# A change to a kernel

A Trainium2 kernel in Tile for eight cores. Each change is traced through the code before it is run; then its result is given, and at the end why.

## The inputs

From the reference program:

~~~python
D_MODEL = 2048
BATCH = 1
SEQ = 1024
DEPTH = 1
N_MIXERS = 3
EXPAND = 2
D_INNER = EXPAND * D_MODEL
CHUNK = 128
A_GROUPS = 8
A_GROUP_DIM = D_INNER // A_GROUPS
B_GROUPS = 8
B_GROUP_DIM = D_INNER // B_GROUPS
POOL_WINDOWS = (2, 4, 8, 16)
C_GROUPS = len(POOL_WINDOWS)
C_GROUP_DIM = D_INNER // C_GROUPS
EPS = 1e-6
kernel_name = "hybrid_gmlp_fnet_pool_encoder"
_drawn_inputs = setup_float32
def setup_float32(seed: int = 0) -> dict:
    key = jax.random.key(0)
    ks = jax.random.split(key, 20)
    na, nb, nc = _layers_of_kind(0), _layers_of_kind(1), _layers_of_kind(2)
    f32 = jnp.float32
    nrm = lambda k, shape, s: jax.random.normal(k, shape, f32) * s
    din = D_MODEL ** -0.5
    dout = D_INNER ** -0.5
    return {
        "x": jax.random.normal(ks[0], (BATCH, SEQ, D_MODEL), f32),
        "a_norm": 1.0 + nrm(ks[1], (na, D_MODEL), 0.05),
        "a_w_in": nrm(ks[2], (na, D_MODEL, 3 * D_INNER), din),
        "a_v_gain": 1.0 + nrm(ks[3], (na, D_INNER), 0.05),
        "a_w_s": nrm(ks[4], (na, A_GROUPS, CHUNK, CHUNK), 0.5 * CHUNK ** -0.5),
        "a_b_s": 1.0 + nrm(ks[5], (na, A_GROUPS, CHUNK), 0.1),
        "a_w_out": nrm(ks[6], (na, D_INNER, D_MODEL), dout),
        "b_norm": 1.0 + nrm(ks[7], (nb, D_MODEL), 0.05),
        "b_w_in": nrm(ks[8], (nb, D_MODEL, 2 * D_INNER), din),
        "b_w_mix": nrm(ks[9], (nb, B_GROUPS, B_GROUP_DIM, B_GROUP_DIM), B_GROUP_DIM ** -0.5),
        "b_w_out": nrm(ks[10], (nb, D_INNER, D_MODEL), dout),
        "c_norm": 1.0 + nrm(ks[11], (nc, D_MODEL), 0.05),
        "c_w_in": nrm(ks[12], (nc, D_MODEL, 2 * D_INNER), din),
        "c_w_mix": nrm(ks[13], (nc, C_GROUPS, C_GROUP_DIM, C_GROUP_DIM), C_GROUP_DIM ** -0.5),
        "c_scale": 1.0 + nrm(ks[14], (nc, D_INNER), 0.1),
        "c_w_out": nrm(ks[15], (nc, D_INNER, D_MODEL), dout),
        "final_norm": 1.0 + nrm(ks[16], (D_MODEL,), 0.05),
    }
def setup_float32(seed=0):
    import zlib
    import numpy as np
    out = dict(_drawn_inputs(seed))
    spreads = {}
    factors = {'a_v_gain': 6.355}
    for name, (base, spread) in spreads.items():
        noise = np.random.default_rng([zlib.crc32(name.encode()), seed]).standard_normal(out[name].shape)
        drawn = base * np.exp(spread * noise) if base else spread * noise
        out[name] = __import__('jax').numpy.asarray(drawn.astype(out[name].dtype))
    for name, factor in factors.items():
        out[name] = (out[name] * factor).astype(out[name].dtype)
    return out
def setup_inputs():
    return {k: jnp.asarray(v).astype(jnp.bfloat16) for k, v in setup_float32(0).items()}
~~~

## The kernel

This version passes the check below.

~~~python
import concourse.tile as tile
from contextlib import ExitStack
from concourse import bass, mybir
from concourse.masks import make_identity
BF = mybir.dt.bfloat16
F32 = mybir.dt.float32
I32 = mybir.dt.int32
ACT = mybir.ActivationFunctionType
ALU = mybir.AluOpType
ENG = mybir.EngineType
GROUP = [list(range(8))]
EPS = 1e-6
D, S, CI, K = 2048, 1024, 4096, 16
G = 512
WARM = 18
OWN = 3
LATE = 5
BLOCKS = [(0, 512), (512, 256), (768, 128), (896, 128)]
def input_shard_spec():
    c8 = ("core_a", "core_b", "hbm")
    return {
        "a_w_out": (None, None, c8),
        "a_w_s": (None, c8, None, None),
        "a_b_s": (None, c8, None),
        "a_v_gain": (None, c8),
        "final_norm": (c8,),
    }
def kernel(tc: tile.TileContext, ins: dict, outs: list) -> None:
    nc = tc.nc
    x, w_in, w_out = ins["x"], ins["a_w_in"], ins["a_w_out"]
    out = outs[0]
    xr = x[0]
    w3 = w_in[0].rearrange("(k p) c -> p k c", p=128)
    with ExitStack() as st:
        const = st.enter_context(tc.tile_pool(name="const", bufs=1))
        wp = st.enter_context(tc.tile_pool(name="wp", bufs=1))
        xin = st.enter_context(tc.tile_pool(name="xin", bufs=4))
        work = st.enter_context(tc.tile_pool(name="work", bufs=2))
        dram = st.enter_context(tc.tile_pool(name="dram", bufs=1, space=bass.MemoryType.DRAM))
        small = st.enter_context(tc.tile_pool(name="small", bufs=4))
        pm = st.enter_context(tc.tile_pool(name="pm", bufs=4, space=bass.MemoryType.PSUM))
        pa = st.enter_context(tc.tile_pool(name="pa", bufs=4, space=bass.MemoryType.PSUM))
        st.enter_context(tc.manual_schedule(engines={ENG.PE, ENG.SP, ENG.Activation, ENG.DVE, ENG.Pool}))
        def aux(shape, dt, name):
            return pa.tile(shape, dt, name=name, tag="aux")
        gr = const.tile([16, 128], BF, name="gr")
        vpid = nc.vector.partition_id()
        wv = wp.tile([128, K, G], BF, name="wv", tag="wv")
        def load_wv(k0, k1):
            return nc.sync.dma_start(out=wv[:, k0:k1, :], in_=w3[:, k0:k1, bass.ds(pid * G + CI, G)])
        xa = xin.tile([128, 2084], BF, name="xa", tag="xt")
        xb = xin.tile([128, 2084], BF, name="xb", tag="xt")
        own_x = {(0, 0): xa[:, 0:512], (0, 1): xa[:, 512:1024], (1, 1): xa[:, 1024:1536], (1, 0): xa[:, 1536:2048],
                 (2, 0): xb[:, 0:512], (2, 1): xb[:, 512:1024]}
        nc.sync.dma_start(out=own_x[0, 0], in_=xr[0:128, 0:512])
        nc.scalar.dma_start(out=xa[:, 512:1536].rearrange("p (n c) -> p n c", n=2), in_=xr[0:256, 512:1024].rearrange("(n p) c -> p n c", p=128))
        nc.scalar.dma_start(out=gr[:], in_=ins["a_norm"][0].rearrange("(k p) -> k p", p=128))
        nc.scalar.dma_start(out=own_x[1, 0], in_=xr[128:256, 0:512])
        pid = nc.sync.partition_id()
        quarter = nc.sync.snap(pid % 4)
        pieces = [const.tile([128, 512], BF, name=f"xp{i}") for i in range(4)]
        def load_piece(i):
            if i == 0:
                src = xr[0:OWN * 128, bass.ds(pid * 128 + 1024, 128)].rearrange("(c p) f -> p c f", p=128)
                return nc.sync.dma_start(out=pieces[0][:, 0:OWN * 128].rearrange("p (c f) -> p c f", f=128), in_=src)
            if i == 1:
                return nc.sync.dma_start(out=pieces[1][:, 0:256], in_=xr[384:512, bass.ds(pid * 256, 256)])
            return nc.sync.dma_start(out=pieces[i][:], in_=xr[bass.ds((pid // 4) * 128 + 256 * i, 128), bass.ds(quarter * 512, 512)])
        def after(load, name):
            tc.add_manual_dep(load.ins, name, mybir.DependencyInfo(mybir.DependencyClass.Sync, mybir.DependencyReason.DATA), reason="behind the broadcast")
        load_wv(0, 2)
        nc.sync.dma_start(out=xb[:, 0:1024], in_=xr[256:384, 0:1024])
        load_wv(2, 4)
        load_piece(0)
        load_wv(4, 6)
        load_wv(6, 8)
        load_wv(8, 10)
        load_piece(1)
        ident = const.tile([128, 128], BF, name="ident")
        make_identity(nc, ident[:])
        mhalf = const.tile([128, 8], F32, name="mhalf")
        nc.gpsimd.memset(mhalf[:], -0.5)
        def rsq(o, i):
            nc.vector.tensor_scalar(o, i, EPS, None, ALU.add)
            nc.gpsimd.tensor_tensor(o, o, mhalf[0:o.shape[0], 0:o.shape[1]], ALU.pow)
        hx = const.tile([128, 8, 16, 65], I32, name="hx")
        lands = [hx[:, c, 8:16, :] for c in range(OWN)]
        lands.append(hx[:, 3].rearrange("p (r t) f -> p r (t f)", t=2))
        lands += [hx[:, c:c + 2].rearrange("p c (q t) f -> p (c q) (t f)", t=4) for c in (4, 6)]
        vg = const.tile([128, 8, G], BF, name="vg")
        ssq = const.tile([128, 8], F32, name="ssq")
        rs = const.tile([128, 8], F32, name="rs")
        ho = [const.tile([128, t, 65], I32, name=f"ho{i}") for i, t in enumerate([1] * OWN + [2, 4, 4])]
        for t in ho[OWN:]:
            nc.gpsimd.memset(t[:, 1:, 64], 0)
        def h_of(k, c, n=1):
            t = hx[:, c, k, 0:64] if n == 1 else hx[:, c:c + n, k, 0:64]
            return t.bitcast(BF)
        def square(xt, w, o):
            jk = work.tile([128, 1024], BF, name="jk", tag="jk", bufs=1)
            nc.scalar.activation(jk[:, 0:w], xt, ACT.Square, scale=float(D) ** -0.5, accum_out=o.bitcast(F32))
        gk = const.tile([128, 16], F32, name="gk")
        gp = const.tile([128, 7], F32, name="gp")
        def turn(xt, n):
            tp = aux([128, 4, 128], BF, "tp")
            for k in range(n):
                nc.tensor.transpose(tp[:, k, :], xt[:, k * 128:(k + 1) * 128], ident[:])
            return tp
        def land(tp, o, g):
            n = g.shape[1]
            nc.vector.tensor_tensor(o[:, :, 0:64].bitcast(BF), tp[:, 0:n], g.unsqueeze(2).to_broadcast([128, n, 128]), ALU.mult)
        def land_act(tp, o, g):
            for k in range(g.shape[1]):
                nc.scalar.activation(o[:, k, 0:64].bitcast(BF), tp[:, k, :], ACT.Copy, scale=g[:, k:k + 1])
        def own(n, q, to=land):
            to(turn(own_x[n, q], 4), hx[:, n, q * 4:q * 4 + 4], gk[:, q * 4:q * 4 + 4])
        def mm_v(pv, n, k0, k1):
            for k in range(k0, k1):
                nc.tensor.matmul(pv[:], h_of(k, n), wv[:, k, :], start=(k == 0), stop=(k == K - 1))
        def end_v(pv, n):
            nc.scalar.activation(vg[:, n, :], pv[:], ACT.Gelu_apprx_tanh, scale=rs[:, n:n + 1])
            j2 = work.tile([128, G], BF, name="j2", tag="us", bufs=3)
            nc.scalar.activation(j2[:], vg[:, n, :], ACT.Square, scale=float(CI) ** -0.5, accum_out=ssq[:, n:n + 1])
        warm = pm.tile([128, G], F32, name="mm")
        pvs = [pm.tile([128, G], F32, name="mm") for n in range(OWN)]
        tiny = const.tile([128, 1], F32, name="tiny")
        nc.scalar.activation(tiny[:], mhalf[:, 0:1], ACT.Gelu_apprx_tanh)
        for i in range(WARM):
            nc.tensor.matmul(warm[:, 0:128], ident[:], ident[:], start=True, stop=True)
        def send(i):
            inc = cc.remote_dma_broadcast_einops(lands[i], ho[i][:].rearrange("p t f -> p (t f)"), remote_sem=cc.sems[i], repeat="R p f -> S p R f")
            cc.wait_inc(cc.sems[i], inc, acquire=[lands[i]])
            return cc.last_trigger.ins.name
        def piece(i):
            n = 2 if i == 1 else 4
            o = ho[OWN + i - 1]
            square(pieces[i][:, 0:n * 128], n * 128, o[:, 0, 64:65])
            land(turn(pieces[i], n), o, gp[:, n - 1:2 * n - 1])
            return send(OWN + i - 1)
        def take(c0, c1, first, step):
            s2 = small.tile([128, c1 - c0], F32, name="s2")
            nc.vector.tensor_reduce(s2[:], hx[:, c0:c1, first:16:step, 64].bitcast(F32), mybir.AxisListType.X, ALU.add)
            rsq(rs[:, c0:c1], s2[:])
        rd = dram.tile([8, 128], F32, name="rd")
        R = const.tile([128, 8, 128], F32, name="R")
        def spread(n0, n1):
            nc.sync.dma_start(out=rd[n0:n1, :].rearrange("n p -> p n"), in_=rs[:, n0:n1])
            nc.sync.dma_start(out=R[:, n0:n1, :], in_=rd[n0:n1, :].unsqueeze(0).to_broadcast([128, n1 - n0, 128]))
        def v_whole(n):
            pv = pm.tile([128, G], F32, name="mm")
            mm_v(pv, n, 0, K)
            end_v(pv, n)
        with tc.collective(replica_groups=GROUP, shared_outs=lands, sems=len(lands)) as cc:
            tp0 = turn(own_x[0, 0], 4)
            tg = aux([128, 1024], BF, "tg")
            nc.tensor.transpose(tg[:, 0:16], gr[:], ident[0:16, 0:16])
            nc.vector.tensor_copy(gk[:], tg[:, 0:16])
            land(tp0, hx[:, 0, 0:4], gk[:, 0:4])
            own(0, 1, land_act)
            own(1, 0)
            nc.vector.tensor_copy(gp[:, 0:1], gk[:, bass.ds(vpid + 8, 1)])
            nc.vector.tensor_copy(gp[:, 1:3], gk[:, bass.ds(vpid * 2, 2)])
            nc.vector.tensor_copy(gp[:, 3:7], gk[:, bass.ds((vpid % 4) * 4, 4)])
            own(1, 1)
            for n in range(2):
                mm_v(pvs[n], n, 0, 2)
            own(2, 0)
            own(2, 1, land_act)
            for n in range(2):
                mm_v(pvs[n], n, 2, 4)
            tp, sent = turn(pieces[0], OWN), []
            for c in range(OWN):
                square(pieces[0][:, c * 128:(c + 1) * 128], 128, ho[c][:, 0, 64:65])
                nc.vector.tensor_scalar(ho[c][:, 0, 0:64].bitcast(BF), tp[:, c, :], gp[:, 0:1], None, ALU.mult)
                sent.append(send(c))
            for k in (10, 12, 14):
                after(load_wv(k, k + 2), sent[0])
            mm_v(pvs[2], 2, 0, 4)
            for k in (4, 6):
                for n in range(OWN):
                    mm_v(pvs[n], n, k, k + 2)
                if k == 4:
                    piece(1)
            for i in range(2, 4):
                after(load_piece(i), sent[0])
            for n in range(OWN):
                square([xa[:, 0:1024], xa[:, 1024:2048], xb[:, 0:1024]][n], 1024, hx[:, n, 7, 64:65])
            take(0, OWN, 7, 1)
            for k in range(8, 16, 2):
                for n in range(OWN):
                    mm_v(pvs[n], n, k, k + 2)
                    if k == 14 and n == 1:
                        piece(2)
            for n in range(OWN):
                end_v(pvs[n], n)
            take(3, 4, 0, 2)
            pv = pm.tile([128, G], F32, name="mm")
            mm_v(pv, 3, 0, 8)
            piece(3)
            mm_v(pv, 3, 8, K)
            end_v(pv, 3)
            take(4, 6, 0, 4)
            spread(0, 6)
        vr = const.tile([4, 128], BF, name="vr")
        nc.sync.dma_start(out=vr[:], in_=ins["a_v_gain"][0].rearrange("(k p) -> k p", p=128))
        wsr = const.tile([128, 128], BF, name="wsr")
        nc.sync.dma_start(out=wsr[:], in_=ins["a_w_s"][0, 0])
        bb = const.tile([128, 128], BF, name="bb")
        nc.sync.dma_start(out=bb[:], in_=ins["a_b_s"][0, 0:1, :].to_broadcast([128, 128]))
        wu = wp.tile([128, K, G], BF, name="wu")
        wg = wp.tile([128, K, G], BF, name="wg")
        nc.sync.dma_start(out=wu[:, 0:8, :], in_=w3[:, 0:8, bass.ds(pid * G, G)])
        take(6, 8, 0, 4)
        spread(6, 8)
        nc.sync.dma_start(out=wu[:, 8:16, :], in_=w3[:, 8:16, bass.ds(pid * G, G)])
        for k in range(0, K, 8):
            nc.sync.dma_start(out=wg[:, k:k + 8, :], in_=w3[:, k:k + 8, bass.ds(pid * G + 2 * CI, G)])
        fn = const.tile([128, 256], BF, name="fn")
        nc.sync.dma_start(out=fn[:], in_=ins["final_norm"][:].unsqueeze(0).to_broadcast([128, 256]))
        xc = wp.tile([128, 8, 256], BF, name="xc")
        nc.sync.dma_start(out=xc[:], in_=xr[:, bass.ds(pid * 256, 256)].rearrange("(n p) c -> p n c", p=128))
        wo = wp.tile([128, 32, 256], BF, name="wo")
        nc.sync.dma_start(out=wo[:], in_=w_out[0].rearrange("(k p) c -> p k c", p=128))
        def norm(n):
            t = hx[:, n, :, 0:64].bitcast(BF)
            nc.vector.tensor_tensor(t, t, R[:, n, :].unsqueeze(1).to_broadcast([128, K, 128]), ALU.mult)
        vgh = const.tile([128, 4], F32, name="vgh")
        wsT = const.tile([128, 128], BF, name="wsT")
        bh = const.tile([128, 128], F32, name="bh")
        for n in range(4, 8):
            v_whole(n)
            if n == 4:
                for i in range(4):
                    norm(i)
            if n == 6:
                norm(4)
                norm(5)
        every = const.tile([128, 8, 8], F32, name="every")
        rv = const.tile([128, 8], F32, name="rv")
        wsn = const.tile([128, 8, 128], BF, name="wsn")
        def small_consts():
            tg2 = aux([128, 1024], BF, "tg2")
            nc.tensor.transpose(tg2[:, 0:4], vr[:], ident[0:4, 0:4])
            nc.tensor.transpose(tg2[:, 128:256], wsr[:], ident[:])
            nc.vector.tensor_scalar(vgh[:], tg2[:, 0:4], 0.5, None, ALU.mult)
            nc.vector.tensor_copy(wsT[:], tg2[:, 128:256])
            nc.vector.tensor_scalar(bh[:], bb[:], 0.5, None, ALU.mult)
        def send_stats():
            with tc.collective(replica_groups=GROUP, shared_outs=[every[:]], sems=1) as cc:
                inc = cc.remote_dma_broadcast_einops(every[:], ssq[:], remote_sem=cc.sems[0], repeat="R p f -> S p R f")
                cc.wait_inc(cc.sems[0], inc, acquire=[every[:]])
        def take_stats():
            nc.vector.tensor_reduce(rv[:], every[:].rearrange("p r n -> p n r"), mybir.AxisListType.X, ALU.add)
            rsq(rv[:], rv[:])
            for n in range(8):
                nc.vector.tensor_scalar(wsn[:, n, :], wsT[:], rv[:, n:n + 1], None, ALU.mult)
        ya_of = {}
        def ya(b):
            if b not in ya_of:
                if b == 0:
                    ya_of[0] = wp.tile([128, 8, 4, 512], BF, name="ya0", tag="ya")
                elif b == 1:
                    ya_of[1] = wp.tile([128, 8, 4, 256], BF, name="ya1", tag="wv")
                else:
                    t = wp.tile([128, 2, 8, 4, 128], BF, name="ya23", tag="ya")
                    ya_of[2], ya_of[3] = t[:, 0], t[:, 1]
            return ya_of[b]
        def moving(k, t0, T):
            return h_of(k, t0 // 128, T // 128)
        def block(b, extra=None, then=None):
            t0, T = BLOCKS[b]
            yT = work.tile([128, 4, 512], BF, name="yT", tag="yT", bufs=1)
            def up(j):
                pu = pm.tile([128, G], F32, name="mm")
                for k in range(K):
                    nc.tensor.matmul(pu[:, 0:T], wu[:, k, j * 128:(j + 1) * 128], moving(k, t0, T), start=(k == 0), stop=(k == K - 1))
                us = work.tile([128, T], BF, name="us", tag="us", bufs=3)
                nc.scalar.activation(us[:], pu[:, 0:T], ACT.Gelu_apprx_tanh)
                return us
            def gate(j, us):
                pg = pm.tile([128, G], F32, name="mm")
                for k in range(K):
                    nc.tensor.matmul(pg[:, 0:T], wg[:, k, j * 128:(j + 1) * 128], moving(k, t0, T), start=(k == 0), stop=(k == K - 1))
                th = work.tile([128, T], F32, name="th", tag="th")
                nc.scalar.activation(th[:], pg[:, 0:T], ACT.Tanh, scale=0.5)
                gt = work.tile([128, T], BF, name="gt", tag="gt")
                nc.vector.scalar_tensor_tensor(gt[:], th[:], 1.0, pg[:, 0:T], ALU.add, ALU.mult)
                nc.vector.tensor_tensor(yT[:, j, 0:T], us[:], gt[:], ALU.mult)
            def spatial(j):
                pS = aux([128, G], F32, "pS")
                for c in range(T // 128):
                    n = t0 // 128 + c
                    nc.tensor.matmul(pS[:, c * 128:(c + 1) * 128], vg[:, n, j * 128:(j + 1) * 128], wsn[:, n, :], start=True, stop=True)
                t1 = work.tile([128, T], BF, name="t1", tag="t1", bufs=4)
                nc.vector.scalar_tensor_tensor(t1[:].rearrange("p (c q) -> p c q", q=128), pS[:, 0:T].rearrange("p (c q) -> p c q", q=128),
                                               vgh[:, j:j + 1], bh[:].unsqueeze(1).to_broadcast([128, T // 128, 128]), ALU.mult, ALU.add)
                return t1
            def close(j, t1):
                nc.vector.tensor_tensor(yT[:, j, 0:T], yT[:, j, 0:T], t1[:], ALU.mult)
            def step(j):
                us = up(j)
                t1 = spatial(j)
                gate(j, us)
                close(j, t1)
            if b == 0:
                us = up(0)
                send_stats()
                small_consts()
                gate(0, us)
                norm(6)
                us = up(1)
                take_stats()
                gate(1, us)
                norm(7)
                us = up(2)
                t1s = [spatial(j) for j in range(4)]
                gate(2, us)
                for j in range(3):
                    close(j, t1s[j])
            else:
                step(0)
                step(1)
                if extra:
                    extra()
                step(2)
            g = ya(b)
            late = [slots for n in range(LATE, 8) for slots in results(n)] if then else []
            with tc.collective(replica_groups=GROUP, shared_outs=[g] + late, sems=6 if then else 1) as cc:
                if b == 0:
                    us = up(3)
                    gate(3, us)
                    close(3, t1s[3])
                else:
                    step(3)
                inc = cc.remote_dma_broadcast_einops(g, yT[:, :, 0:T], remote_sem=cc.sems[0], repeat="R p j t -> S p R j t")
                cc.wait_inc(cc.sems[0], inc, acquire=[g])
                if then:
                    then(cc)
        oas = {}
        def results(n):
            if n < 7:
                oa = xin.tile([128, 1042], I32, name="oa", tag="xt")
            else:
                oa = xin.tile([128, 1050], I32, name="oa7", bufs=1)
            parts, w0, col = [], 0, 0
            for c in [128] if n == 7 else [128, 128] if n in (5, 6) else [256]:
                f = c // 2
                both = oa[:, w0 + 1:w0 + 9 + 8 * f].rearrange("p (r f) -> p r f", f=f + 1)
                parts.append((col, c, both[:, :, 0:f], both))
                w0, col = w0 + 9 + 8 * f, col + c
            if n == 7:
                for i, (c, w1) in enumerate([(80, w0 + 17), (48, w0 + 337)]):
                    data = oa[:, w1:w1 + 4 * c].rearrange("p (r f) -> p r f", r=8)
                    parts.append((col, c, data, oa[:, w0 + 1 + 8 * i:w0 + 9 + 8 * i].unsqueeze(2)))
                    col += c
            oas[n] = oa, parts
            nc.gpsimd.memset(oa[:, 0:1].bitcast(F32), EPS)
            return [p for part in parts for p in (part[3:] if part[3].shape[2] > 1 else part[2:])]
        def project(n, cc, sems, hooks={}):
            b = max(i for i in range(4) if BLOCKS[i][0] <= n * 128)
            g = ya(b)
            t0 = n * 128 - BLOCKS[b][0]
            oa, parts = oas[n]
            sent = {}
            def cast(i, to, src):
                inc = cc.remote_dma_broadcast_einops(to, src, remote_sem=cc.sems[i], repeat="R p f -> S p R f")
                sent.setdefault(i, []).append((inc, to))
            def arrive(i):
                cc.wait_inc(cc.sems[i], sum(inc for inc, to in sent[i]), acquire=[to for inc, to in sent[i]])
            rest = []
            for h, (col, c, data, slots) in enumerate(parts):
                f = c // 2
                po = aux([128, 512], F32, "po")
                cols = slice(col, col + c)
                direct = n == 7 and h == 2
                if direct:
                    nc.tensor.matmul(po[:, 0:c], ident[:], xc[:, n, cols], start=True, stop=False)
                for kk in range(32):
                    nc.tensor.matmul(po[:, 0:c], g[:, kk // 4, kk % 4, t0:t0 + 128], wo[:, kk, cols], start=(kk == 0 and not direct), stop=(kk == 31))
                if direct:
                    o32 = po[:, 0:c]
                else:
                    o32 = work.tile([128, 256], F32, name="o32", tag="o32")[:, 0:c]
                    nc.vector.tensor_tensor(o32, po[:, 0:c], xc[:, n, cols], ALU.add)
                og = work.tile([128, 129], I32, name="og", tag="og", bufs=3)
                j3 = work.tile([128, 256], BF, name="j3", tag="us", bufs=3)
                nc.scalar.activation(j3[:, 0:c], o32, ACT.Square, scale=float(D) ** -0.5, accum_out=og[:, f:f + 1].bitcast(F32))
                early = slots.shape[2] == 1
                if early:
                    cast(sems[1], slots, og[:, f:f + 1])
                hooks.get((h, 0), lambda: None)()
                nc.vector.tensor_tensor(og[:, 0:f].bitcast(BF), o32, fn[:, cols], ALU.mult)
                if early:
                    rest.append((data, og[:, 0:f]))
                else:
                    cast(sems[0], slots, og[:, 0:f + 1])
                    if h + 1 == len(parts) or n == 7:
                        arrive(sems[0])
                hooks.get((h, 1), lambda: None)()
            if rest:
                arrive(sems[1])
                for to, src in rest:
                    cast(sems[2], to, src)
                arrive(sems[2])
        def project_one(n):
            slots = results(n)
            with tc.collective(replica_groups=GROUP, shared_outs=slots, sems=1) as cc:
                project(n, cc, [0])
        rfs = {}
        def rms(n, first=True, last=True):
            oa, parts = oas[n]
            w, f = 0, parts[0][1] // 2 + 1
            if len(parts) > 1:
                w = 1 + 8 * f
                if first:
                    nc.vector.tensor_reduce(oa[:, w:w + 1].bitcast(F32), oa[:, 0:w:f].bitcast(F32), mybir.AxisListType.X, ALU.add)
            if not last:
                return
            words = oa[:, w:w + 17] if n == 7 else oa[:, w:w + 8 * f + 1:f]
            rfs[n] = small.tile([128, 1], F32, name="s3")
            nc.vector.tensor_reduce(rfs[n][:], words.bitcast(F32), mybir.AxisListType.X, ALU.add)
            if n < 7:
                nc.gpsimd.tensor_tensor(rfs[n][:], rfs[n][:], mhalf[:, 0:1], ALU.pow)
            else:
                nc.vector.reciprocal(rfs[n][:], rfs[n][:])
                nc.scalar.activation(rfs[n][:], rfs[n][:], ACT.Sqrt)
        fos = {}
        def scale(n, r0, r1):
            oa, parts = oas[n]
            if n not in fos:
                fos[n] = xin.tile([128, 8, 256], BF, name="fo", tag="xt")
            for h, (col, c, data, slots) in enumerate(parts):
                o, res = fos[n][:, r0:r1, col:col + c], data[:, r0:r1].bitcast(BF)
                if h == 2:
                    nc.scalar.activation(o, res, ACT.Copy, scale=rfs[n][:])
                else:
                    nc.vector.tensor_scalar(o, res, rfs[n][:], None, ALU.mult)
        def store(n, r0, r1):
            nc.sync.dma_start(out=out[0, n * 128:(n + 1) * 128, r0 * 256:r1 * 256], in_=fos[n][:, r0:r1, :].rearrange("p r f -> p (r f)"))
        def final(n):
            rms(n)
            scale(n, 0, 8)
            store(n, 0, 8)
        block(0)
        block(1)
        project_one(0)
        project_one(1)
        final(0)
        project_one(2)
        final(1)
        project_one(3)
        final(2)
        block(2, lambda: final(3))
        project_one(4)
        def ending(cc):
            project(5, cc, [1])
            nc.scalar.activation(tiny[:], mhalf[:, 0:1], ACT.Sqrt, scale=-1.0)
            def half5():
                rms(5)
                scale(5, 0, 4)
                store(5, 0, 4)
            def last5():
                scale(5, 4, 8)
                store(5, 4, 8)
            project(6, cc, [2], {(0, 1): half5, (1, 1): last5})
            def half6():
                scale(6, 0, 4)
                store(6, 0, 4)
            project(7, cc, [3, 4, 5], {(0, 0): lambda: rms(6), (1, 1): half6})
            scale(6, 4, 8)
            store(6, 4, 8)
            rms(7)
            for r0, r1 in ((0, 2), (2, 4), (4, 8)):
                scale(7, r0, r1)
                store(7, r0, r1)
        block(3, lambda: final(4), ending)
~~~

## The check

Each version is built for the chip and then run in the instruction-level simulator with its race detector on. The run must end, and the outputs must be finite and agree with the reference within bounds. A version can fail by a data race, a semaphore race, a deadlock, NaN or inf, wrong values, a read of memory that it has not written, or a refusal by the build. The simulator fills memory that was never written with NaN and refuses most reads of bytes that still belong to an earlier tile. Tile gives a tile its slot at its first write; tiles of one tag take their slots in the order in which the code first writes them, while other ready work may be reordered; a deadlock over slots is found when the kernel is built.

## Change 1, to the kernel above

~~~diff
--- before.py
+++ after.py
@@ -58,14 +58,15 @@
         nc.scalar.dma_start(out=own_x[1, 0], in_=xr[128:256, 0:512])
         pid = nc.sync.partition_id()
         quarter = nc.sync.snap(pid % 4)
-        pieces = [const.tile([128, 512], BF, name=f"xp{i}") for i in range(4)]
+        pieces = [const.tile([128, c], BF, name=f"xp{i}") for i, c in enumerate([OWN * 128, 256, 1024])]
         def load_piece(i):
             if i == 0:
                 src = xr[0:OWN * 128, bass.ds(pid * 128 + 1024, 128)].rearrange("(c p) f -> p c f", p=128)
-                return nc.sync.dma_start(out=pieces[0][:, 0:OWN * 128].rearrange("p (c f) -> p c f", f=128), in_=src)
+                return nc.sync.dma_start(out=pieces[0][:].rearrange("p (c f) -> p c f", f=128), in_=src)
             if i == 1:
-                return nc.sync.dma_start(out=pieces[1][:, 0:256], in_=xr[384:512, bass.ds(pid * 256, 256)])
-            return nc.sync.dma_start(out=pieces[i][:], in_=xr[bass.ds((pid // 4) * 128 + 256 * i, 128), bass.ds(quarter * 512, 512)])
+                return nc.sync.dma_start(out=pieces[1][:], in_=xr[384:512, bass.ds(pid * 256, 256)])
+            src = xr[512:1024].rearrange("(i c p) f -> c p i f", c=2, p=128)[bass.ds(pid // 4, 1), :, :, bass.ds(quarter * 512, 512)]
+            return nc.sync.dma_start(out=pieces[2][:].rearrange("p (i f) -> p i f", i=2).unsqueeze(0), in_=src)
         def after(load, name):
             tc.add_manual_dep(load.ins, name, mybir.DependencyInfo(mybir.DependencyClass.Sync, mybir.DependencyReason.DATA), reason="behind the broadcast")
         load_wv(0, 2)
@@ -134,8 +135,9 @@
         def piece(i):
             n = 2 if i == 1 else 4
             o = ho[OWN + i - 1]
-            square(pieces[i][:, 0:n * 128], n * 128, o[:, 0, 64:65])
-            land(turn(pieces[i], n), o, gp[:, n - 1:2 * n - 1])
+            src = pieces[1][:] if i == 1 else pieces[2][:, (i - 2) * 512:(i - 1) * 512]
+            square(src, n * 128, o[:, 0, 64:65])
+            land(turn(src, n), o, gp[:, n - 1:2 * n - 1])
             return send(OWN + i - 1)
         def take(c0, c1, first, step):
             s2 = small.tile([128, c1 - c0], F32, name="s2")
@@ -181,8 +183,7 @@
                     mm_v(pvs[n], n, k, k + 2)
                 if k == 4:
                     piece(1)
-            for i in range(2, 4):
-                after(load_piece(i), sent[0])
+            after(load_piece(2), sent[0])
             for n in range(OWN):
                 square([xa[:, 0:1024], xa[:, 1024:2048], xb[:, 0:1024]][n], 1024, hx[:, n, 7, 64:65])
             take(0, OWN, 7, 1)
@@ -209,12 +210,10 @@
         nc.sync.dma_start(out=bb[:], in_=ins["a_b_s"][0, 0:1, :].to_broadcast([128, 128]))
         wu = wp.tile([128, K, G], BF, name="wu")
         wg = wp.tile([128, K, G], BF, name="wg")
-        nc.sync.dma_start(out=wu[:, 0:8, :], in_=w3[:, 0:8, bass.ds(pid * G, G)])
+        nc.sync.dma_start(out=wu[:], in_=w3[:, :, bass.ds(pid * G, G)])
         take(6, 8, 0, 4)
         spread(6, 8)
-        nc.sync.dma_start(out=wu[:, 8:16, :], in_=w3[:, 8:16, bass.ds(pid * G, G)])
-        for k in range(0, K, 8):
-            nc.sync.dma_start(out=wg[:, k:k + 8, :], in_=w3[:, k:k + 8, bass.ds(pid * G + 2 * CI, G)])
+        nc.sync.dma_start(out=wg[:], in_=w3[:, :, bass.ds(pid * G + 2 * CI, G)])
         fn = const.tile([128, 256], BF, name="fn")
         nc.sync.dma_start(out=fn[:], in_=ins["final_norm"][:].unsqueeze(0).to_broadcast([128, 256]))
         xc = wp.tile([128, 8, 256], BF, name="xc")
@@ -367,7 +366,6 @@
                 sent.setdefault(i, []).append((inc, to))
             def arrive(i):
                 cc.wait_inc(cc.sems[i], sum(inc for inc, to in sent[i]), acquire=[to for inc, to in sent[i]])
-            rest = []
             for h, (col, c, data, slots) in enumerate(parts):
                 f = c // 2
                 po = aux([128, 512], F32, "po")
@@ -391,17 +389,14 @@
                 hooks.get((h, 0), lambda: None)()
                 nc.vector.tensor_tensor(og[:, 0:f].bitcast(BF), o32, fn[:, cols], ALU.mult)
                 if early:
-                    rest.append((data, og[:, 0:f]))
+                    cast(sems[2], data, og[:, 0:f])
                 else:
                     cast(sems[0], slots, og[:, 0:f + 1])
                     if h + 1 == len(parts) or n == 7:
                         arrive(sems[0])
                 hooks.get((h, 1), lambda: None)()
-            if rest:
-                arrive(sems[1])
-                for to, src in rest:
-                    cast(sems[2], to, src)
-                arrive(sems[2])
+            for i in sems[1:]:
+                arrive(i)
         def project_one(n):
             slots = results(n)
             with tc.collective(replica_groups=GROUP, shared_outs=slots, sems=1) as cc:
@@ -467,9 +462,10 @@
                 scale(6, 0, 4)
                 store(6, 0, 4)
             project(7, cc, [3, 4, 5], {(0, 0): lambda: rms(6), (1, 1): half6})
+            rms(7, last=False)
             scale(6, 4, 8)
             store(6, 4, 8)
-            rms(7)
+            rms(7, first=False)
             for r0, r1 in ((0, 2), (2, 4), (4, 8)):
                 scale(7, r0, r1)
                 store(7, r0, r1)
~~~

### Trace

**1. The diff, hunk by hunk.**
- `pieces`: four tiles of 512 bf16 columns become three of 384, 256 and 1024. `load_piece(2)` now fills both later pieces with one DMA through a four-dim source and `unsqueeze(0)` on the SBUF side.
- `piece(i)`: reads `src`, a slice of `pieces[1]` or `pieces[2]`.
- The loop `for i in range(2, 4)` becomes one `after(load_piece(2), sent[0])`.
- `wu` and `wg`: one DMA each instead of two halves. The second `wu` half now precedes `spread(6, 8)`.
- `project`: `rest` goes. An early part's data is cast on `sems[2]` at once, and the waits after the part loop become `for i in sems[1:]`.
- `ending`: `rms(7)` splits into `last=False` and `first=False`, on either side of `scale(6, 4, 8)`.

**2. Size and rows of the joined piece.** The old tiles take 4 × 1024 = 4096 bytes per partition. The new ones take 768 + 512 + 2048 = 3328, so space shrinks. Old rows start at `(pid // 4) * 128 + 256 * i`: for pid 0, 512 and 768; for pid 5, 640 and 896. New rows are 512 + 256i + 128c + p with c = `pid // 4`: for pid 0, 512 and 768; for pid 5, 640 and 896; for pid 7, 640 and 896. The columns remain `quarter * 512`. The maximum c is 1 in a dim of size 2, so the dynamic index is in bounds. The values match.

**3. Shape of the destination.** The source is [1, 128, 2, 512]. The destination `pieces[2][:].rearrange("p (i f) -> p i f", i=2).unsqueeze(0)` is [1, 128, 2, 512] as well. Could the leading unit dim displace the partitions? The Trainium skill says that a DMA takes the partition of an SBUF operand from dim 0, and that a later dim stepping partitions mis-addresses. Here dim 0 has count 1 and moves nothing, while dim 1 steps partitions. If the unit dim is dropped before lowering, the pattern is [128, 2, 512] and is ordinary. If it is kept, the pattern is the warned form. The lowering of unit dims is not printed. Nothing printed shows a refusal, so this remains an open risk rather than a finding. In flat element terms the pattern names exactly all 128 × 1024 elements once.

**4. Readers of the piece.** `piece(2)` takes columns 0:512 and `piece(3)` takes 512:1024, which are i = 0 and i = 1 of the DMA. `square` gets width 512, `turn(src, 4)` reads four blocks of 128, and `gp[:, 3:7]` is as before. `piece(1)` takes `pieces[1][:]`, 256 wide, written whole by `load_piece(1)`. `pieces[0]` is 384 wide, and its readers take `c * 128` for c up to 2, which ends at 384. No unwritten column is read. The first reader of `pieces[2]` is `piece(2)`, in the k = 14 trip, after the load is issued. Tile orders it behind the DMA.

**5. The removed load loop.** Both old loads were put behind `sent[0]`, and the single one still is. Does this stall the sync queue in a cycle? `sent[0]` is the trigger of the first `send`, which needs `pieces[0]`. Its load was issued earlier on the same queue, without waiting on anything later. No cycle arises.

**6. `wu` and `wg`.** `wu[:]` is [128, 16, 512], 1024-byte runs, 2048 of them; over 16 engines that is 128 each, far below the skill's 65,535. `spread(6, 8)` now follows the whole load on sync and waits for `rs[:, 6:8]` from `take(6, 8, 0, 4)`. That depends on the broadcast of piece 3, already sent in the closed collective. The `wg` load behind it waits only in issue. Neither tile has a tag that recycles a slot, and the first readers, `up(0)` and `gate(0, us)`, come later. This hunk changes timing only.

**7. `project` for n = 0 to 6.** `sems` is `[0]`, `[1]` or `[2]`, so `sems[1:]` is empty and no wait is added. Their slots are 3-D with f + 1 columns, 129 or 65, so `early` is false and `arrive(sems[0])` stays at the last part. Nothing else indexes `sems[2]`.

**8. `project` for n = 7.** `sems` is `[3, 4, 5]`.
- h = 0: c = 128, slots of 65 columns; cast on 3, then `arrive(3)` since `n == 7`.
- h = 1: c = 80, slots of one column; the statistic is cast on 4, `og[:, 0:40]` is written, the data is cast on 5.
- h = 2: c = 48, the statistic on 4, then data `og[:, 0:24]` on 5.
- After the loop: `arrive(4)` and `arrive(5)`, each for the sum of two increments.

Can the wait on 4 be met by increments of the data? They go to 5. Can one of 4's two casts satisfy it alone? The threshold is the sum of both, and no smaller value is waited for. Two casts per semaphore were also counted this way by the `sent` list before.

**9. The wait that went.** The old code held data until `arrive(sems[1])`. Did that wait guard memory? With w0 = 521, statistics land in columns 522–529 and 530–537, and data in 538–857 and 858–1049; the tile has 1050. The regions are disjoint. `late` lists both data and slots of these parts through `part[2:]`, so the collective opens them for peers before any cast. The data source `og[:, 0:f]` is written before its cast, and column f, still being read by the statistic's cast, is untouched. The wait served order of traffic, not safety.

**10. Buffers of `og`.** The tag has three slots. Project 7 uses three; the first reuses a slot from project 6, whose broadcasts depend on no later instruction. Casting data sooner releases slots sooner. If the waits block the issuing queue, every core still triggers all four casts before `arrive(4)`, so no core waits for a peer that is itself held there.

**11. The split `rms(7)`.** f = 65 and w = 521. The first half reduces `oa[:, 0:521:65]`: columns 0, 65, …, 455, 520, nine words, being EPS and eight statistics from semaphore 3. It writes column 521, outside every remote region. The second half reads `oa[:, 521:538]`, 17 words: that partial sum and two sets of eight, all acquired by `arrive(4)`. Then `reciprocal` and the ACT `Sqrt` follow. `last=False` returns before `rfs[7]` is made, and `first=False` makes it before `scale(7, ...)` reads it. The reduction is done once in total.

**12. Neighbours in the ending.** `scale(6, 4, 8)` reads `rfs[6]`, from `rms(6)` in hook (0, 0), and writes `fos[6]`, made in `half6`. The DVE work between the two `rms` halves touches no column of `oa[7]`. Its store covers columns 1024 to 2048 only, so no overlap with `half6`.

**13. Weighing.** No certain fault was found. The riskiest new access is the `load_piece(2)` destination with its unit dim before the partitions; the equal shapes and element-for-element coverage support it, while its lowering is unseen. The early data cast is closed by the separate semaphore 5, the `part[2:]` entries of `late`, and `arrive(i)` over `sems[1:]`. The forecast is a pass, with a refusal or misaddressing at the new DMA as the main alternative.

Verdict before the run: it passes the check (chance of passing: 77 in 100).

### Result

The version was refused by the build.

~~~text
ValueError: I-295: neuron-cc cannot compile the DMA traced at kernel.py:86. Its destination access pattern on xp2_133 is [[1, 1], [512, 256], [1, 512]] ([step, count] in elements, after Bass reshaped it to match the other side), starting at element 0. Dim 0 has a step of 1, but dim 0 on SB visits partitions, which are 1024 elements apart in this tensor. To stay inside one partition, make that partition dim 0 with a count of 1 and put the steps in later dims, for example tile[p : p + 1, :].rearrange("o (a b) -> o a b", b=...). To visit several partitions, step a multiple of 1024 elements, or issue one DMA for each step of dim 0.
~~~

## Trying a fix

The message refuses the destination on `xp2_133`: its dim 0 has step 1, while partitions are 1024 elements apart. Step 3 left this open. `unsqueeze(0)` puts a unit dim before the partitions; [1024, 128] and [512, 2] then appear joined as [512, 256], leaving [1, 1] in front. The dim exists only to match the one kept by `bass.ds(pid // 4, 1)` in the source. A repair can supply one DMA whose dim 0 is the 128 partitions on both sides. A 384-row window from 512 + 128 * (pid // 4) holds three blocks; blocks 0 and 2 are the wanted rows, 256 apart. The shape becomes [128, 2, 512] without any unit dim. The other printed `unsqueeze(0)` calls are on DRAM sources.

~~~diff
--- before.py
+++ after.py
@@ -66,6 +66,6 @@
             if i == 1:
                 return nc.sync.dma_start(out=pieces[1][:], in_=xr[384:512, bass.ds(pid * 256, 256)])
-            src = xr[512:1024].rearrange("(i c p) f -> c p i f", c=2, p=128)[bass.ds(pid // 4, 1), :, :, bass.ds(quarter * 512, 512)]
-            return nc.sync.dma_start(out=pieces[2][:].rearrange("p (i f) -> p i f", i=2).unsqueeze(0), in_=src)
+            src = xr[bass.ds((pid // 4) * 128 + 512, 384), bass.ds(quarter * 512, 512)].rearrange("(i p) f -> p i f", p=128)
+            return nc.sync.dma_start(out=pieces[2][:].rearrange("p (i f) -> p i f", i=2), in_=src[:, 0:3:2, :])
         def after(load, name):
             tc.add_manual_dep(load.ins, name, mybir.DependencyInfo(mybir.DependencyClass.Sync, mybir.DependencyReason.DATA), reason="behind the broadcast")
~~~

The destination now starts with 128 partitions, like the accepted load of `pieces[0]`. The window ends at row 640 + 384 = 1024 at most, so it stays in bounds, and `0:3:2` keeps exactly blocks 0 and 2. No space is added. The remaining risks are the stepped slice of a dynamic source and a second fault in the joined weight loads or the earlier casts of project 7, which the build had not reached; neither looks likely. Chance of passing: 88 in 100.

The patched version passed the check.

The run confirms that the patched version builds and passes the check; it was not run on a chip. The patch cures the fault and gives up no part of the change: the two pieces still arrive in one DMA. The joined weight loads, the earlier data casts and the split `rms(7)` ran only together with it, so no run proves any of them alone.

## Why change 1 failed

On the SBUF side of a DMA, dim 0 must be the partition dim. The build's message states this, and the Trainium skill likewise takes the partition of a DMA's SBUF operand from dim 0 only. Before the change, each later piece had its own load into `pieces[i][:]`, a two-dim tile whose dim 0 was the partitions, so no unit dim had to be matched.

On a chip. The build refuses this version, so no program exists and nothing reaches a chip.

The trace in hindsight. Step 3 visited the right line and closed it wrongly. It wrote "dim 0 has count 1 and moves nothing, while dim 1 steps partitions", and then "Nothing printed shows a refusal, so this remains an open risk rather than a finding". It left open that a unit dim might be dropped. The printed `unsqueeze(0)` puts partitions at dim 1, against the dim-0 rule that the step had itself cited; that should have been the finding. The skill page describes partition steps in a later dim as building, while the message shows this form refused, so the kind of failure was harder to predict than the fault.

Step 9's "The old code held data until `arrive(sems[1])`" is also false: `cc.wait_inc` executes nothing by default, and the data casts touch none of its `acquire` buffers, here the statistics columns. For the same reason that step's "The wait served order of traffic, not safety" is false: the wait ordered no traffic. The conclusion that nothing was lost stands. Step 10's "the first reuses a slot from project 6" is wrong too: twelve `og` tiles are written, and with three slots taken in rotation the tenth, the first of project 7, follows the seventh, which is the second part of project 5. Nothing turns on it, and the patched version passed with both hunks in place.

To carry over. When a DMA is reshaped to join two loads, write out the SBUF side's [step, count] list and check that dim 0 is the partition dim. An `unsqueeze(0)` added only to match a one-element source index puts a unit dim there and the partitions behind it.
